# A change to a kernel

A Trainium2 kernel in raw Bass. Each change is traced through the code before it is run; then its result is given, and at the end why.

## The inputs

From the reference program:

~~~python
D_MODEL = 2048
BATCH = 1
SEQ = 512
DEPTH = 1
DEC_BATCH = 8
DEC_SEQ = 8
PAST_LEN = 512
PAGE_SIZE = 128
N_HEADS = 8
HEAD_DIM = 128
D_ATT = N_HEADS * HEAD_DIM
N_KV_HEADS = 2
GROUP = N_HEADS // N_KV_HEADS
IDX_HEADS = 16
IDX_DIM = 64
TOPK_MAX = 256
D_CONV = 1024
CONV_WIDTH = 31
N_META = 16
Q_BLOCK = 128
N_BRANCH = 2
DEEPNORM_ALPHA = (2.0 * DEPTH) ** 0.25
DEEPNORM_BETA = (8.0 * DEPTH) ** -0.25
LN_EPS = 1e-5
NEG = -1e30
IN_SPLITS = (D_ATT, N_KV_HEADS * HEAD_DIM, N_KV_HEADS * HEAD_DIM, IDX_HEADS * IDX_DIM, IDX_DIM,
             IDX_HEADS, D_ATT, 2 * D_CONV, D_CONV, N_BRANCH * D_MODEL)
D_IN = sum(IN_SPLITS)
kernel_name = 'dsa_conformer_gated_hybrid_step'
_drawn_inputs = setup_inputs
def setup_inputs(seed: int = 0) -> dict:
    key = jax.random.key(seed)
    ks = jax.random.split(key, 24)
    n_pages = PAST_LEN // PAGE_SIZE
    n_used = DEC_BATCH * n_pages
    n_phys = (n_used * 5 + 3) // 4
    f32 = jnp.float32
    nrm = lambda k, s: jax.random.normal(k, s, f32)
    page_table = jax.random.permutation(ks[6], n_phys)[:n_used].reshape(DEC_BATCH, n_pages).astype(jnp.int32)
    return {
        'x_prompt': nrm(ks[0], (BATCH, SEQ, D_MODEL)),
        'x_sample': nrm(ks[1], (DEC_BATCH, DEC_SEQ, D_MODEL)),
        'cache_k': nrm(ks[2], (n_phys, PAGE_SIZE, N_KV_HEADS, HEAD_DIM)),
        'cache_v': nrm(ks[3], (n_phys, PAGE_SIZE, N_KV_HEADS, HEAD_DIM)),
        'cache_idx_k': nrm(ks[4], (n_phys, PAGE_SIZE, IDX_DIM)),
        'state_conv': 0.5 * nrm(ks[5], (DEC_BATCH, CONV_WIDTH - 1, D_CONV)),
        'page_table': page_table,
        'meta_tokens': nrm(ks[7], (N_META, D_MODEL)),
        'w_in': nrm(ks[8], (D_MODEL, D_IN)) * D_MODEL ** -0.5,
        'ln_idx_g': 1.0 + 0.05 * nrm(ks[9], (IDX_DIM,)),
        'ln_idx_b': 0.02 * nrm(ks[10], (IDX_DIM,)),
        'w_dw': nrm(ks[11], (CONV_WIDTH, D_CONV)) * CONV_WIDTH ** -0.5,
        'b_dw': 0.02 * nrm(ks[12], (D_CONV,)),
        'ln_conv_g': 1.0 + 0.05 * nrm(ks[13], (D_CONV,)),
        'ln_conv_b': 0.02 * nrm(ks[14], (D_CONV,)),
        'w_att_out': nrm(ks[15], (D_ATT, D_MODEL)) * (D_ATT ** -0.5 * DEEPNORM_BETA),
        'w_conv_out': nrm(ks[16], (D_CONV, D_MODEL)) * (D_CONV ** -0.5 * DEEPNORM_BETA),
        'w_o': nrm(ks[17], (D_MODEL, D_MODEL)) * (D_MODEL ** -0.5 * DEEPNORM_BETA),
        'ln_post_g': 1.0 + 0.05 * nrm(ks[18], (D_MODEL,)),
        'ln_post_b': 0.02 * nrm(ks[19], (D_MODEL,)),
    }
def setup_inputs(seed=0):
    import zlib
    import numpy as np
    out = dict(_drawn_inputs(seed))
    spreads = {}
    factors = {'b_dw': 8.0, 'ln_conv_g': 8.0, 'ln_conv_b': 47.727, 'ln_post_b': 2.917, 'cache_k': 2.939}
    for name, (base, spread) in spreads.items():
        noise = np.random.default_rng([zlib.crc32(name.encode()), seed]).standard_normal(out[name].shape)
        drawn = base * np.exp(spread * noise) if base else spread * noise
        out[name] = __import__('jax').numpy.asarray(drawn.astype(out[name].dtype))
    for name, factor in factors.items():
        out[name] = (out[name] * factor).astype(out[name].dtype)
    return out
~~~

## The kernel

This version passes the check below. Parts that the changes do not touch are left out, as marked.

~~~python
from contextlib import ExitStack
import concourse.bass as bass
import numpy as np
from concourse import mybir
F32 = mybir.dt.float32
F32R = mybir.dt.float32r
I32 = mybir.dt.int32
ALU = mybir.AluOpType
ACT = mybir.ActivationFunctionType
AX_X = mybir.AxisListType.X
ds = bass.ds
P = 128
D = 2048
SEQ = 512
META = 16
LP = SEQ + META
DB = 8
DS = 8
PAST = 512
PAGES = PAST // P
HEADS, DH, KVH = 8, 128, 2
GROUP = HEADS // KVH
IH, IDIM = 16, 64
DC = 1024
CW = 31
TAIL = CW - 1
ALPHA = 2.0 ** 0.25
EPS = 1e-5
TOK = LP + DB * DS
HALF = TOK // 2
OUTT = slice(META, TOK)
OUTW = TOK - META
OUTH = OUTW // 2
YROWS = [P, P, P, P, OUTW - 4 * P]
IQ0 = P
IQW = TOK - IQ0
KC = D // P
TILES = 5
ROWS = [P, P, P, P, TOK - 4 * P]
LAST = LP - 4 * P
LS = PAST + DS
CUT = dict(q=0, kv=1024, iq=1536, ik=2560, za=2640, ga=3664, gb=4688, zc=5712, gt=6736)
MASKED = -3.0e38
TAKEN = -3.4e38
BETWEEN = -3.2e38
FAR = -1.0e32
PAD = 8
TOP_P = min(256, SEQ // 4)
TOP_S = min(256, LS // 4)
EXT = TAIL + LP
UW = EXT + DB * (TAIL + DS)
N_KV, N_IK, N_IQ, N_Q, N_GT, N_ZA, N_CU, N_Z2, N_G2, N_BR, N_WO = 0, 4, 5, 13, 21, 45, 47, 71, 77, 85, 101
# ... lines 53 to 56 left out
N_END = 117
C_OF = N_IQ
GT1 = N_ZA - N_GT
C_ID, C_TRI, C_DIV, C_SLOPE, C_PAD, C_NEW, C_DIV2, C_END = 0, 128, 256, 264, 267, 275, 291, 307
E_DIST, E_DIST4, E_REP, E_END = 0, LP, 2 * LP, 2 * LP + 3 * P
# ... lines 62 to 82 left out
        at = 4 * P + r if r < LAST else PAST + (r - LAST) % DS
        e[r, E_DIST4:E_DIST4 + LP] = k - at
    for half in range(2):
# ... lines 86 to 105 left out
LANDED = landed_after()
def build(nc, x_prompt, x_sample, cache_k, cache_v, cache_idx_k, state_conv, page_table,
# ... lines 108 to 114 left out
    def at(name, shape, dt, offset):
        return nc.alloc_sbuf_tensor_at(name, shape, dt, offset=base + offset)
    XB = KC * TOK * 4
# ... lines 118 to 124 left out
    BL = KC * P * 4
# ... lines 126 to 128 left out
    B0 = W0 + 6 * BL
    HB = 8 * TOK * 4
    xn = at("xn", [P, KC, TOK], F32, B0)
    qT = at("qT", [P, 8, TOK], F32, B0)
    iqT = at("iqT", [P, 8, TOK], F32, B0 + HB)
    zc = at("zc", [P, 8, TOK], F32, B0 + HB)
# ... lines 135 to 148 stand in the diff
    kv = at("kv", [P, TILES, 2 * KVH * DH], F32, R0 + 7104)
    v_new = at("v_new", [DS, DB // 2, KVH * DH], F32, R0 + 7104)
    scores_s = at("scores_s", [P, KVH, LP], F32, R0 + 13120)
    S0 = R0 + 17344
    bias_w = [P, 2 * P, 3 * P, 4 * P, PAD + LP]
    bias_at = [0, P, 3 * P, 6 * P, 10 * P]
    bias = at("bias", [P, sum(bias_w)], F32, S0)
    scores = at("scores", [P, 2, LP], F32, S0 + 7264)
    ikiw = at("ikiw", [P, TILES, IDIM + IH], F32, S0 + 11488)
    tmp_gate = at("tmp_gate", [P, 2, OUTW], F32, S0 + 7264)
# ... lines 159 to 164 stand in the diff
    q_new = at("q_new", [P, KVH, DB, GROUP * DS], F32, S0)
    pT_new = at("pT_new", [DS, 2, P], F32, R0 + 5248)
    U = at("U", [P, 8, UW], F32, R0)
    tmp_lin = at("tmp_lin", [P, 2, TOK], F32, R0 + 27584)
    tmp_tanh = at("tmp_tanh", [P, 2, TOK], F32, R0 + 27584 + 4736)
# ... lines 170 to 174 left out
    both_gates = at("both_gates", [P, KC, 2 * OUTW], F32, B0)
    gate0, gate1 = both_gates[:, :, 0:OUTW], both_gates[:, :, OUTW:]
    M0 = B0 + 2 * XB
    cst = at("cst", [P, C_END], F32, M0)
    ones = at("ones", [P, P], F32, M0 + 1248)
# ... lines 180 to 186 stand in the diff
    state = at("state", [P, 2, DC], F32, M0 + 3488)
    c_acc = at("c_acc", [P, TOK], F32, M0 + 3488)
    c_sum = at("c_sum", [P, TOK], F32, M0 + 3488 + 2368)
    c_rstd = at("c_rstd", [P, TOK], F32, M0 + 3488 + 4736)
    tailT = at("tailT", [P, 8, TAIL + DB * DS], F32, M0 + 3488 + 4736)
    yst = at("yst", [P, TILES, 24], F32, M0 + 3488 + 4736)
    m_tmp = at("m_tmp", [P, 2, OUTW], F32, M0 + 3488)
    ident = cst[:, C_ID:C_ID + P]
# ... lines 195 to 197 left out
    wcol = small[:, 48:56]
# ... lines 199 to 207 left out
    wcol_last = small[:, 125:127]
    with ExitStack() as ctx:
        ps_t = ctx.enter_context(nc.psum_tensor("ps", [P, 8 * 512], F32))
        ps = ps_t[:, :].rearrange("p (b n) -> p b n", b=8)
        def sem(name):
            return ctx.enter_context(nc.semaphore(name))
# ... lines 214 to 218 left out
        consts2_here = sem("consts2_here")
# ... lines 220 to 224 left out
        block_used = sem("block_used")
# ... lines 226 to 229 left out
        kv_ready = sem("kv_ready")
        ikiwT_ready = sem("ikiwT_ready")
        ikiw_out = sem("ikiw_out")
        ikiw_ready = sem("ikiw_ready")
        ik_var = sem("ik_var")
        ik_std = sem("ik_std")
        ik_ready = sem("ik_ready")
        tile_taken = sem("tile_taken")
        turned = sem("turned")
        turned_taken = sem("turned_taken")
# ... lines 240 to 246 stand in the diff
        sums_out = sem("sums_out")
        q_cleared = sem("q_cleared")
        last_scored = sem("last_scored")
        dw_out = sem("dw_out")
        dwT_ready = sem("dwT_ready")
        bias_ready = sem("bias_ready")
# ... lines 253 to 324 left out
        idx_stored = sem("idx_stored")
        iq_new_ready = sem("iq_new_ready")
# ... lines 327 to 336 left out
        O_NEW = [GROUPS + 4, GROUPS + 6]
        PAIRS = GT1 // 2
        assert PAIRS == O_NEW[1]
        HEAD_UNITS = 3 * IH
        STEPS = HEAD_UNITS // 2
# ... lines 342 to 349 stand in the diff
            return 2 if i < TILES - 1 else 4
        def units(s):
            i, h0, nh = groups[s]
            per = nh // 4
# ... lines 354 to 360 left out
        def _(sp):
# ... lines 362 to 370 left out
            def load_tile(n, c0, buf):
                buffer_free(n)
                sp.dma_start(raw[:, buf, :].rearrange("p (k c) -> p k c", k=KC),
                             w_cols(c0).rearrange("(k p) c -> p k c", p=P)).then_inc(raw_here[buf], 16)
            def load_tiles(n0, count, c0, c1=None):
                with sp.Fori(0, count // 2) as i:
                    if c1 is None:
                        load_tile(n0 + i * 2, c0 + i * 256, n0 % 2)
                        load_tile(n0 + 1 + i * 2, c0 + P + i * 256, (n0 + 1) % 2)
                    else:
                        load_tile(n0 + i * 2, c0 + i * P, n0 % 2)
                        load_tile(n0 + 1 + i * 2, c1 + i * P, (n0 + 1) % 2)
# ... lines 383 to 393 left out
            sp.dma_start(cst[:, :], consts).then_inc(consts_here, 16)
# ... lines 395 to 398 left out
            sp.dma_start(raw[:, 0, 0:KC * 80].rearrange("p (k c) -> p k c", k=KC),
                         w_cols(CUT["ik"], width=80).rearrange("(k p) c -> p k c", p=P)).then_inc(raw_here[0], 16)
# ... lines 401 to 408 left out
            def page(b, n):
                return sp.value_load(pages[0:1, b * PAGES + n:b * PAGES + n + 1], min_val=0,
                                     max_val=cache_k.shape[0] - 1)
            def load_idx(b):
                half = slice(64 * (b % 2), 64 * (b % 2) + 64)
# ... lines 414 to 422 stand in the diff
            sp.wait_ge(iw_stored, 16)
            for h in range(IH):
                p0 = 64 * (h % 2) + DS * (h // 2)
                sp.dma_start(wcol[p0:p0 + DS, :], iw_dram[LAST:ROWS[4], h:h + 1].rearrange("(b t) o -> t (b o)", t=DS),
                             allow_slow_non_contiguous=True).then_inc(wcol_here, 16)
            for j in range(IH // 2):
                sp.dma_start(wcol_last[LAST * j:LAST * (j + 1), :], iw_dram[0:LAST, 2 * j:2 * j + 2]
                             ).then_inc(wcol_here, 16)
            load_tile(N_Q, CUT["q"], N_Q % 2)
            sp.wait_ge(kv_ready, TILES)
            for t in range(4):
                for c, o in ((0, k_prompt), (1, v_prompt)):
                    sp.dma_start(o[0, t * P:(t + 1) * P].rearrange("t g d -> t (g d)"),
                                 kv[:, t, 256 * c:256 * c + 256]).then_inc(stored, 16)
                    stores[0] += 1
            for c, o, s in ((0, k_prompt, k_sample), (1, v_prompt, v_sample)):
                sp.dma_start(o[0, 4 * P:LP].rearrange("t g d -> t (g d)"),
                             kv[0:LAST, 4, 256 * c:256 * c + 256]).then_inc(stored, 16)
                sp.dma_start(s.rearrange("b t g d -> (b t) (g d)"),
                             kv[LAST:ROWS[4], 4, 256 * c:256 * c + 256]).then_inc(stored, 16)
                stores[0] += 2
            kv_stores = stores[0]
            sp.wait_ge(ik_ready, TILES)
            for t in range(4):
                sp.dma_start(idx_k_prompt[0, t * P:(t + 1) * P, :], ik_norm[:, t, 0, :]).then_inc(idx_stored, 16)
# ... lines 448 to 460 stand in the diff
                        v = page(4 * half + b, n)
                        sp.dma_start(vpage[:, b, n, :], cache_v[ds(v, 1)].rearrange("a t g d -> (a t) (g d)")
                                     ).then_inc(vpage_here, 16)
            def load_k(k, some=range(4)):
                half, g = divmod(k, KVH)
                for b4 in some:
                    for n in range(PAGES):
                        v = page(4 * half + b4, n)
                        sp.dma_start(kTs[:, b4, n * P:(n + 1) * P],
                                     cache_k[ds(v, 1), g].rearrange("a d t -> (a d) t")).then_inc(kTs_here, 16)
# ... lines 471 to 478 left out
            sp.wait_ge(bias_ready, TILES)
# ... lines 480 to 559 left out
        def _(pool):
            steps = [0]
            def link(ins):
                steps[0] += 1
                ins.then_inc(pool_step, 1)
                pool.wait_ge(pool_step, steps[0])
            def split_lo(n, buf, width=KC * P):
                pool.wait_ge(hi_ready, n + 1)
                nc.gpsimd.tensor_tensor(wlo[:, buf, 0:width], raw[:, buf, 0:width],
                                        whi[:, buf, 0:width].bitcast(F32), ALU.subtract).then_inc(lo_ready, 1)
# ... lines 570 to 576 left out
                                        ).then_inc(first_lo if k < 3 else lo_ready, 1)
            for n in range(1, N_IK):
                split_lo(n, n % 2)
            split_lo(N_IK, 0, KC * 80)
# ... lines 581 to 587 stand in the diff
                for b in range(2):
                    split_lo(N_Q + 2 + b + i * 2, (N_Q + b) % 2)
            split_lo(N_ZA, N_ZA % 2)
            def silu_za(n, j):
                pool.wait_ge(tile_taken, n - C_OF + 3)
# ... lines 593 to 597 left out
                nc.gpsimd.tensor_tensor(q, q, t, ALU.mult).then_inc(za_used, 1)
            def silu_zc(n, j):
                pool.wait_ge(tile_taken, n - C_OF + 3)
# ... lines 601 to 603 left out
                nc.gpsimd.tensor_tensor(lin, t, lin, ALU.add).then_inc(zc_done, 1)
# ... lines 605 to 632 left out
            src, dst = (N_END - 1) % 2, N_END % 2
# ... lines 634 to 639 left out
        def _(act):
            def split_hi(n, buf, landed, width=KC * P, first=False):
                act.wait_ge(raw_here[buf], landed)
                if not first:
                    act.wait_ge(block_used, n - 1)
                nc.scalar.activation(whi[:, buf, 0:width], raw[:, buf, 0:width], ACT.Copy).then_inc(hi_ready, 1)
            def tile_ps(b, width=OUTH):
                return ps[:, 2 * b:2 * b + 2, 0:width]
            def pairs(a):
                return a.rearrange("p (h t) -> p h t", h=2)
            def flat(a, j, cols=OUTT):
                return pairs(a[:, j, cols]) if isinstance(j, int) else \
                    a[:, ds(j, 1), cols].rearrange("p a (h t) -> p (a h) t", h=2)
            def each_pair(n0, count, take):
                with act.Fori(0, count // 2) as i:
                    for b in range(2):
                        n = n0 + b
                        split_hi(n + 1 + i * 2, (n + 1) % 2, LANDED[n + 1] + i * 16)
                        act.wait_ge(block_used, n + 1 + i * 2)
                        take(i, b)
            for k in range(KC):
                act.wait_ge(x_here[min(k, 3 + k // 4)], 16)
                nc.scalar.activation(xhi[:, k, :], xn[:, k, :], ACT.Copy).then_inc(xhi_ready, 1)
# ... lines 663 to 672 left out
            for t in range(TILES):
                if t < 4:
                    act.wait_ge(kv_out, t + 1)
                else:
                    act.wait_ge(block_used, N_IK)
                nc.scalar.activation(kv[0:ROWS[t], t, :], ps[0:ROWS[t], t, :], ACT.Copy).then_inc(kv_ready, 1)
            act.wait_ge(kv_ready, TILES)
            act.sem_inc(tile_taken, 2)
            split_hi(5, 1, LANDED[5])
            act.wait_ge(block_used, N_IK + 1)
            nc.scalar.activation(pairs(ikiwT[:, :]), ps[0:80, 5:7, 0:HALF], ACT.Copy).then_inc(ikiwT_ready, 1)
# ... lines 684 to 740 stand in the diff
                nc.scalar.activation(pairs(tmp_gate[:, b, :]), tile_ps(b), ACT.Tanh, scale=0.5).then_inc(tile_taken, 1)
                act.wait_ge(tile_taken, N_GT - C_OF + b + 3 + i * 2)
                act.dma_start(gates[i * 2 + b], tmp_gate[:, b, :]).then_inc(gate_stored[b], 16)
            def before_pair(s):
                if 1 <= s <= GROUPS:
# ... lines 746 to 748 left out
                    for k in range(4):
                        act.wait_ge(pT_out, 4 * (s - 1) + k + 1)
                        if nh == 8:
                            src, dst = [a.rearrange("p (u t) -> p u t", u=2)[:, :, 0:(i + 1) * P]
                                        for a in (ps[:, 4 + k, :], pT[:, k, :])]
                        else:
                            src, dst = [a[:, 0:(i + 1) * P] for a in (ps[:, 4 + k, :], pT[:, k, :])]
                        nc.scalar.activation(dst, src, ACT.Copy).then_inc(pT_ready, 1)
                if s == O_LAST:
                    act.wait_ge(last_pT_out, 1)
                    nc.scalar.activation(pT[:, 0, :], ps[:, 5, :], ACT.Copy)
                    nc.scalar.activation(pT[0:LAST, 1, 0:P], ps[0:LAST, 6, 0:P], ACT.Copy).then_inc(last_pT_ready, 1)
# ... lines 761 to 766 left out
            def exps(s):
                if s < GROUPS:
                    n = (groups[s][0] + 1) * P
                    for j, (h, count, k, off) in enumerate(units(s)):
                        act.wait_ge(max_ready, count + 1)
                        nc.scalar.activation(probs[:, k, off:off + n], probs[:, k, off:off + n], ACT.Exp,
                                             bias=neg_max[:, j:j + 1], accum_out=exp_sum[:, j:j + 1]
# ... lines 774 to 778 left out
                if s in (S_NEW[1], S_NEW[3]):
                    half = S_NEW.index(s) // 2
                    for g in range(KVH):
                        act.wait_ge(s_max, 2 * half + g + 1)
                        nc.scalar.activation(scores_s[:, g, 0:LS], scores_s[:, g, 0:LS], ACT.Exp,
                                             bias=neg_max[:, g:g + 1], accum_out=exp_sum[:, g:g + 1]).then_inc(s_exp, 1)
# ... lines 785 to 841 left out
            def normed(j):
# ... lines 843 to 846 left out
                nc.scalar.activation(tmp_lin[:, b, META:LP], U[:, j, TAIL + META:EXT], ACT.Identity,
                                     scale=half_g[:, j:j + 1], bias=half_b[:, j:j + 1])
                nc.scalar.activation(tmp_lin[:, b, LP:TOK].rearrange("p (b t) -> p b t", b=DB),
                                     sample_cols(U, j)[:, :, TAIL:], ACT.Identity,
                                     scale=half_g[:, j:j + 1], bias=half_b[:, j:j + 1]).then_inc(lin_ready, 1)
# ... lines 852 to 891 left out
            for r in range(16):
# ... lines 893 to 898 left out
                elif n + 1 < N_END:
                    src, dst = (n + 1) % 2, n % 2
# ... lines 901 to 907 left out
                for t in {1: (0, 1), 2: (2, 3), 3: (4,)}.get(r, ()):
                    rows = YROWS[t]
                    nc.scalar.mul(y[0:rows, t, :], y[0:rows, t, :], ALPHA).then_inc(y_scaled, 1)
            for i, t in enumerate(Y_ORDER):
                rows = YROWS[t]
# ... lines 913 to 915 left out
        def _(dve):
            steps = [0]
            def link(ins):
                steps[0] += 1
                ins.then_inc(dve_step, 1)
                dve.wait_ge(dve_step, steps[0])
# ... lines 922 to 927 left out
            dve.wait_ge(ikiw_ready, 2)
# ... lines 929 to 934 left out
            nc.vector.tensor_scalar(var, var, EPS, None, ALU.add).then_inc(ik_var, 1)
            dve.wait_ge(ik_std, 1)
            link(nc.vector.reciprocal(rs, rs))
            for t in range(TILES):
                r = ROWS[t]
                a = ik_norm[0:r, t, 0, :]
                link(nc.vector.tensor_scalar(a, ikiw[0:r, t, 0:IDIM], mv[0:r, 2 * t:2 * t + 1], rs[0:r, t:t + 1],
                                             ALU.subtract, ALU.mult))
                link(nc.vector.tensor_tensor(a, a, idx_gb[0:r, 0, :], ALU.mult))
                link(nc.vector.tensor_tensor(a, a, idx_gb[0:r, 1, :], ALU.add))
                nc.vector.tensor_copy(ik_norm[0:r, t, 1, :], a).then_inc(ik_ready, 1)
# ... lines 946 to 958 stand in the diff
            def gather(j):
                nc.vector.tensor_copy(iq_last[:, LAST * j:LAST * (j + 1)], iqT[:, j, 4 * P:LP])
                for par in range(2):
                    new = iqT[64 * par:64 * par + 64, j, LP:TOK].rearrange("p (b o t) -> p o b t", o=2, t=DS)
                    for odd in range(2):
# ... lines 964 to 972 stand in the diff
                    nc.vector.tensor_scalar(sc(i), src, w, None, ALU.mult).then_inc(relu_used, 1)
# ... lines 974 to 991 stand in the diff
                    nc.vector.max(top8[0:rows, :], sc(i)).then_inc(topk_step, 1)
                    dve.wait_ge(topk_step, done + 1 + r * 2)
                    nc.vector.memset(wait_carrier, 0.0)
# ... lines 995 to 1011 stand in the diff
            nc.vector.tensor_copy(q_last[:, :].rearrange("p (h t) -> p h t", h=HEADS), qT[:, :, 4 * P:LP]
                                  ).then_inc(q_last_ready, 1)
            for s in range(GROUPS + 1):
                if s >= 1:
# ... lines 1016 to 1245 left out
        def _(pe):
            mm = nc.tensor.matmul
# ... lines 1248 to 1287 left out
            def one_tile(n0, b, i=0, **cols):
                n = n0 + b
                block_ready(n + i * 2)
                pe.wait_ge(tile_taken, n - C_OF + 1 + i * 2)
                if isinstance(n0, int) and N_CU <= n < N_G2 and kind_at(n)[0] in ("ga", "gb"):
                    cols = dict(t0=0, width=HALF)
                tile_block(n % 2, 2 * b, **cols).then_inc(block_used, 1)
            def tile_pair(n0, i, **cols):
                for b in range(2):
                    one_tile(n0, b, i, **cols)
            def tiles(n0, count, **cols):
                turns = count // 4
                if turns:
                    with pe.Fori(0, turns) as i:
                        tile_pair(n0, i * 2, **cols)
                        tile_pair(n0 + 2, i * 2, **cols)
                if count % 4:
                    tile_pair(n0 + 4 * turns, 0, **cols)
            for n in range(2):
# ... lines 1307 to 1318 left out
                ins.then_inc(block_used, 1)
# ... lines 1320 to 1324 left out
            for k in range(KC):
                for m, (b, x) in enumerate(((0, xhi), (0, xlo), (1, xhi))):
                    for half in range(2):
                        ins = mm(ps[0:80, 5 + half, 0:HALF], w[b][:, k, :], x[:, k, half * HALF:(half + 1) * HALF],
                                 start=(k == 0 and m == 0), stop=(k == KC - 1 and m == 2))
            ins.then_inc(block_used, 1)
            pe.wait_ge(consts_here, 16)
            pe.wait_ge(dw_here, 16 * 6)
            for j in range(8):
# ... lines 1334 to 1405 stand in the diff
                    mm(ps[32 * b4:32 * b4 + 32, 4 + g, :], q_new[:, g, 4 * half + b4, :], kTs[:, b4, :],
                       start=True, stop=True)
                for b4 in range(4):
                    b = 4 * half + b4
                    mm(ps[32 * b4:32 * b4 + 32, 6, DS * g:DS * g + DS], q_new[:, g, b, :],
                       kT[:, g, LP + DS * b:LP + DS * b + DS], start=True, stop=True).then_inc(s_logits, 1)
            def before_pair(s):
# ... lines 1413 to 1421 left out
                if s == O_LAST:
# ... lines 1423 to 1425 left out
                    nc.tensor.transpose(ps[0:LAST, 6, 0:P], probs_last[:, 4 * P:LP], ident).then_inc(last_pT_out, 1)
# ... lines 1427 to 1433 left out
            def within_pair(s):
# ... lines 1435 to 1452 left out
                if s == S_LAST:
                    pe.wait_ge(q_last_ready, 1)
                    pe.wait_ge(o_taken, GROUPS)
                    for g in range(KVH):
                        rows = slice(64 * g, 64 * g + 64)
# ... lines 1458 to 1460 left out
                    s4 = bias[0:r, bias_at[4] + PAD:bias_at[4] + PAD + LP]
# ... lines 1462 to 1474 left out
                if s in O_NEW:
# ... lines 1476 to 1479 left out
                    for g in range(KVH):
# ... lines 1481 to 1485 left out
                        for b4 in range(4):
                            rows = slice(32 * b4, 32 * b4 + 32)
                            ins = mm(ps[rows, 7, out], pT_new[:, g, rows], v_new[:, b4, v], start=False, stop=True)
                    ins.then_inc(s_o_out, 1)
                if s in S_NEW:
# ... lines 1491 to 1498 left out
                    if k % 2 == 0:
                        r = ROWS[4]
                        s4 = bias[0:r, bias_at[4] + PAD:bias_at[4] + PAD + LS]
# ... lines 1502 to 1616 left out
~~~

## The check

Each version is built for the chip and then run in the instruction-level simulator with its race detector on. The run must end, and the outputs must be finite and agree with the reference within bounds. A version can fail by a data race, a semaphore race, a deadlock, NaN or inf, wrong values, a read of memory that it has not written, or a refusal by the build. The simulator fills memory that was never written with NaN and refuses most reads of bytes that still belong to an earlier tile.

## Change 1, to the kernel above

~~~diff
--- before.py
+++ after.py
@@ -135,14 +135,12 @@
     vpage = at("vpage", [P, 4, PAGES, 2 * DH], F32, B0 + HB)
     dist_c = at("dist_c", [P, 2 * LP], F32, B0 + HB)
     rep_c = at("rep_c", [P, 3 * P], F32, B0 + HB + 16384)
-    idx_kT = at("idx_kT", [P, DB // 2, PAST], F32, B0)
-    w_sel = at("w_sel", [P, DB, ROWS[4]], F32, B0 + 8192)
-    ik_norm = at("ik_norm", [P, TILES, 2, IDIM], F32, B0 + 10752)
+    idx_kT = at("idx_kT", [P, DB // 2, PAST], F32, B0 + HB + 4224)
+    relus = at("relus", [P, 8, 4 * P], F32, B0)
     dw_rows = at("dw_rows", [CW + 3, DC], F32, B0 + 13312)
     idx_gb = at("idx_gb", [P, 2, IDIM], F32, B0 + 17408)
     R0 = B0 + 2 * HB
     kT = at("kT", [P, KVH, TOK], F32, R0)
-    ikT2 = at("ikT2", [P, LP], F32, B0 + 13312)
     ik_new = at("ik_new", [P, DB * DS], F32, R0 + 4736)
     iq_last = at("iq_last", [P, IH // 2 * LAST], F32, R0 + 5248)
     w_last = at("w_last", [P, 2, ROWS[4]], F32, R0 + 5760)
@@ -159,6 +157,8 @@
     pT = at("pT", [P, GROUP, 4 * P], F32, S0 + 12000)
     bias_s = at("bias_s", [P, LP], F32, S0 + 2048)
     ikiwT = at("ikiwT", [IDIM + IH, TOK], F32, S0 + 17184)
+    ikT2 = at("ikT2", [P, LP], F32, S0 + 15136)
+    w_sel = at("w_sel", [P, DB, ROWS[4]], F32, S0 + 17248)
     o_rows = at("o_rows", [P, KVH * DH], F32, R0 + 13120)
     q_last = at("q_last", [P, HEADS * LAST], F32, R0 + 4736)
     iq_new = at("iq_new", [P, DB // 2, 2, IH // 2 * DS], F32, S0 + 13088)
@@ -180,7 +180,8 @@
     dwT = at("dwT", [P, 8, CW + 3], F32, M0 + 1760)
     small = at("small", [P, 128], F32, M0 + 2848)
     pages = at("pages", [1, DB * PAGES], I32, M0 + 3360)
-    relus = at("relus", [P, 4, 4 * P], F32, M0 + 3488)
+    ik_norm = at("ik_norm", [P, TILES, 2, IDIM], F32, M0 + 3488)
+    few = at("few", [P, 2, LAST + DB // 2 * DS], F32, M0 + 3488 + 4096)
     probs = at("probs", [P, GROUP, 4 * P], F32, M0 + 3488)
     probs_last = at("probs_last", [P, LP], F32, M0 + 3488)
     kTs = at("kTs", [P, DB // 2, PAST], F32, M0 + 3488)
@@ -240,7 +241,11 @@
         iw_stored = sem("iw_stored")
         wcol_here = sem("wcol_here")
         wsel_ready = sem("wsel_ready")
-        idx_here = [sem(f"idx_here{i}") for i in range(4)]
+        idx_here = [sem(f"idx_here{i}") for i in range(DB // 2)]
+        few_out = sem("few_out")
+        few_ready = sem("few_ready")
+        prod_out = sem("prod_out")
+        prod_ready = sem("prod_ready")
         idx_out = sem("idx_out")
         relu_ready = sem("relu_ready")
         relu_used = sem("relu_used")
@@ -342,8 +347,16 @@
         even = [(2 * (k // 3), 1 + k % 3) for k in range(STEPS)]
         odd = [(h + 1, i) for h, i in even]
         head_units = even[:1] + [u for k in range(1, STEPS) for u in (even[k], odd[k - 1])] + odd[-1:]
-        def idx_bank(v):
-            return (2048, 3072, 1024)[v % 3]
+        UNITS_BY = [0, 8, 16, 23, 29, 35, 41, HEAD_UNITS]
+        assert all(head_units[u][0] // 2 <= g + 1 for g in range(6) for u in range(UNITS_BY[g], UNITS_BY[g + 1]))
+        unit_bank = [(4, 5, 6, 7, 1, 3)[u % 6] for u in range(HEAD_UNITS)]
+        unit_bank[HEAD_UNITS - 2] = 2
+        unit_after = [max([k + 1 for k in range(u) if unit_bank[k] == unit_bank[u]], default=0)
+                      for u in range(HEAD_UNITS)]
+        PRODS = 2 + DB
+        PROD_PAIRS = PRODS // 2
+        def few_cols(v):
+            return slice(0, LAST) if v < 2 else slice(LAST + DS * (v // 2 - 1), LAST + DS * (v // 2))
         Y_BANK = 4
         Y_ORDER = (0, 1, 2, 4, 3)
         def y_parts(i):
@@ -414,9 +427,7 @@
                 for n in range(PAGES):
                     v = page(b, n)
                     sp.dma_start(idx_kT[half, b // 2, n * P:(n + 1) * P],
-                                 cache_idx_k[ds(v, 1), :, :].rearrange("a d t -> (a d) t")).then_inc(idx_here[b % 4], 16)
-            for b in range(4):
-                load_idx(b)
+                                 cache_idx_k[ds(v, 1), :, :].rearrange("a d t -> (a d) t")).then_inc(idx_here[b // 2], 16)
             load_tiles(N_IQ, 8, CUT["iq"])
             sp.wait_ge(ikiw_ready, 2)
             sp.dma_start(iw_dram[:, :], ikiw[0:ROWS[4], 4, IDIM:]).then_inc(iw_stored, 16)
@@ -448,13 +459,19 @@
             sp.dma_start(idx_k_prompt[0, 4 * P:LP, :], ik_norm[0:LAST, 4, 0, :]).then_inc(idx_stored, 16)
             sp.dma_start(idx_k_sample.rearrange("b t d -> (b t) d"), ik_norm[LAST:ROWS[4], 4, 0, :]
                          ).then_inc(idx_stored, 16)
-            for b in range(4, DB):
-                load_idx(b)
-            load_tile(N_Q + 1, CUT["q"] + P, (N_Q + 1) % 2)
-            sp.wait_ge(idx_out, HEAD_UNITS + 2 + DB)
-            sp.dma_start(dist_c[:, :], consts2[:, 0:2 * LP]).then_inc(consts2_here, 16)
-            sp.dma_start(rep_c[:, :], consts2[:, E_REP:E_END]).then_inc(consts2_here, 16)
-            load_tiles(N_Q + 2, 6, CUT["q"] + 2 * P)
+            for q in (1, 2):
+                load_tile(N_Q + q, CUT["q"] + q * P, (N_Q + q) % 2)
+            sp.wait_ge(idx_out, HEAD_UNITS)
+            sp.wait_ge(iq_new_ready, IH // 2)
+            for p in range(DB // 2):
+                load_idx(2 * p)
+                load_idx(2 * p + 1)
+                if p == 0:
+                    sp.dma_start(dist_c[:, :], consts2[:, 0:2 * LP]).then_inc(consts2_here, 16)
+                    sp.dma_start(rep_c[:, :], consts2[:, E_REP:E_END]).then_inc(consts2_here, 16)
+                q = p + 3
+                load_tile(N_Q + q, CUT["q"] + q * P, (N_Q + q) % 2)
+            load_tile(N_Q + 7, CUT["q"] + 7 * P, (N_Q + 7) % 2)
             def load_v(half, some=range(4)):
                 for b in some:
                     for n in range(PAGES):
@@ -581,7 +598,7 @@
             with pool.Fori(0, (N_Q + 2 - N_IQ) // 2) as i:
                 for b in range(2):
                     split_lo(N_IQ + b + i * 2, (N_IQ + b) % 2)
-            pool.wait_ge(idx_stored, 16 * 6)
+            pool.wait_ge(relu_used, HEAD_UNITS)
             pool.wait_ge(hi_ready, N_Q + 3)
             nc.gpsimd.memset(qT[:, :, 0:META], 0.0).then_inc(q_cleared, 1)
             with pool.Fori(0, (N_ZA - N_Q - 2) // 2) as i:
@@ -684,57 +701,73 @@
             act.wait_ge(dw_out, 1)
             nc.scalar.activation(dwT[:, :, :], ps[:, 7, 0:8 * (CW + 3)].rearrange("p (j r) -> p j r", j=8), ACT.Copy
                                  ).then_inc(dwT_ready, 1)
-            def take_iq(first):
-                def take(i, b):
-                    j = i * 2 + b + first
-                    dst = iqT[:, j, IQ0:TOK] if isinstance(j, int) else \
-                        iqT[:, ds(j, 1), IQ0:TOK].rearrange("p a t -> p (a t)")
-                    nc.scalar.activation(dst, ps[:, 2 * b, 0:IQW], ACT.Copy).then_inc(tile_taken, 1)
-                return take
-            each_pair(N_IQ, 2, take_iq(0))
+            scale = (IDIM ** -0.5) * (IH ** -0.5)
+            def take_iq(j):
+                act.wait_ge(block_used, N_IQ + j + 1)
+                nc.scalar.activation(iqT[:, j, IQ0:TOK], ps[:, 2 * (j % 2), 0:IQW], ACT.Copy).then_inc(tile_taken, 1)
+            def take_units(u0, u1):
+                for u in range(u0, u1):
+                    n = (head_units[u][1] + 1) * P
+                    act.wait_ge(idx_out, u + 1)
+                    if u >= 8:
+                        act.wait_ge(relu_used, u - 7)
+                    nc.scalar.activation(relus[:, u % 8, 0:n], ps[:, unit_bank[u], 0:n], ACT.Relu, scale=scale
+                                         ).then_inc(relu_ready, 1)
+            def next_hi(n):
+                split_hi(n + 1, (n + 1) % 2, LANDED[n + 1])
+            next_hi(N_IQ)
+            take_iq(0)
             act.wait_ge(ikiw_out, 1)
             nc.scalar.activation(ikiw[:, 0:4, :], ps[:, 5, 0:320].rearrange("p (t c) -> p t c", t=4), ACT.Copy
                                  ).then_inc(ikiw_ready, 1)
             nc.scalar.activation(ikiw[0:ROWS[4], 4, :], ps[0:ROWS[4], 5, 320:400], ACT.Copy).then_inc(ikiw_ready, 1)
-            each_pair(N_IQ + 2, 2, take_iq(2))
+            next_hi(N_IQ + 1)
             act.wait_ge(ik_var, 1)
             nc.scalar.activation(rs, mv.rearrange("p (t c) -> p t c", c=2)[:, :, 1], ACT.Sqrt).then_inc(ik_std, 1)
-            each_pair(N_IQ + 4, 4, take_iq(4))
+            take_iq(1)
+            next_hi(N_IQ + 2)
             act.wait_ge(turned, 1)
-            nc.scalar.activation(kT[:, :, 0:512], ps[:, 4:6, :], ACT.Copy).then_inc(turned_taken, 1)
+            nc.scalar.activation(ikT2[:, 0:512], ps[:, 7, :], ACT.Copy).then_inc(turned_taken, 1)
             act.wait_ge(turned, 2)
-            nc.scalar.activation(kT[:, :, 512:TOK], ps[:, 6, 0:160].rearrange("p (g t) -> p g t", g=2), ACT.Copy
-                                 ).then_inc(turned_taken, 1)
-            act.wait_ge(turned, 3)
-            nc.scalar.activation(ikT2[:, 0:512], ps[:, 7, :], ACT.Copy).then_inc(turned_taken, 1)
-            act.wait_ge(turned, 4)
-            nc.scalar.activation(ikT2[:, 512:LP], ps[:, 2, 0:LAST], ACT.Copy)
-            nc.scalar.activation(ik_new[:, :], ps[:, 2, LAST:80], ACT.Copy).then_inc(turned_taken, 1)
-            scale = (IDIM ** -0.5) * (IH ** -0.5)
-            for u, (h, i) in enumerate(head_units):
-                n = (i + 1) * P
-                act.wait_ge(idx_out, u + 1)
-                if u >= 4:
-                    act.wait_ge(relu_used, u - 3)
-                nc.scalar.activation(relus[:, u % 4, 0:n], ps[:, 4 + u % 4, 0:n], ACT.Relu, scale=scale
-                                     ).then_inc(relu_ready, 1)
-            act.wait_ge(relu_used, HEAD_UNITS)
-            for v in range(2 + DB):
-                n, o = (LP if v < 2 else LS), idx_bank(v)
-                act.wait_ge(idx_out, HEAD_UNITS + v + 1)
-                if v >= 2:
-                    act.wait_ge(sums_out, v - 1)
-                nc.scalar.activation(scores[:, v % 2, 0:n], ps_t[:, o:o + n], ACT.Relu, scale=scale
-                                     ).then_inc(relu_ready, 1)
-            act.wait_ge(sums_out, 2 + DB)
-            nc.scalar.activation(bias[0:ROWS[4], bias_at[4] + PAD:], ps_t[0:ROWS[4], 0:LP], ACT.Copy
-                                 ).then_inc(last_scored, 1)
-            def take_q(i, b):
-                nc.scalar.activation(flat(qT, i * 2 + b), tile_ps(b), ACT.Copy, scale=DH ** -0.5
-                                     ).then_inc(tile_taken, 1)
-            act.wait_ge(idx_stored, 16 * 6)
-            each_pair(N_Q, 8, take_q)
-            act.wait_ge(relu_used, HEAD_UNITS)
+            nc.scalar.activation(ikT2[:, 512:LP], ps[:, 4, 0:LAST], ACT.Copy)
+            nc.scalar.activation(ik_new[:, :], ps[:, 4, LAST:80], ACT.Copy).then_inc(turned_taken, 1)
+            take_iq(2)
+            for g in range(5):
+                take_units(UNITS_BY[g], UNITS_BY[g] + 2)
+                next_hi(N_IQ + 3 + g)
+                take_units(UNITS_BY[g] + 2, UNITS_BY[g + 1])
+                take_iq(3 + g)
+            take_units(UNITS_BY[5], HEAD_UNITS)
+            for q in range(8):
+                n = N_Q + q
+                next_hi(n)
+                if q == 0:
+                    act.wait_ge(relu_used, HEAD_UNITS)
+                    act.wait_ge(idx_stored, 16 * 6)
+                if q == 1:
+                    act.wait_ge(few_out, 1)
+                    nc.scalar.activation(few[:, :, :], ps[:, 6:8, 0:LAST + DB // 2 * DS], ACT.Relu, scale=scale
+                                         ).then_inc(few_ready, 1)
+                if 1 <= q <= PROD_PAIRS:
+                    for v in (2 * q - 2, 2 * q - 1):
+                        act.wait_ge(prod_out, v + 1)
+                        if v >= 2:
+                            act.wait_ge(sums_out, v - 1)
+                        nc.scalar.activation(scores[:, v % 2, 0:512], ps[:, 4 + v % 2, :], ACT.Relu, scale=scale
+                                             ).then_inc(prod_ready, 1)
+                if q == PROD_PAIRS + 1:
+                    act.wait_ge(sums_out, PRODS)
+                    s4 = bias[0:ROWS[4], bias_at[4] + PAD:]
+                    nc.scalar.activation(s4[:, 0:512], ps[0:ROWS[4], 6, :], ACT.Copy).then_inc(last_scored, 1)
+                    nc.scalar.activation(s4[:, 512:], ps[0:ROWS[4], 7, P:P + LAST], ACT.Copy).then_inc(last_scored, 1)
+                if q == 7:
+                    act.wait_ge(turned, 3)
+                    nc.scalar.activation(kT[:, :, 0:512], ps[:, 4:6, :], ACT.Copy).then_inc(turned_taken, 1)
+                    act.wait_ge(turned, 4)
+                    nc.scalar.activation(kT[:, :, 512:TOK], ps[:, 6, 0:160].rearrange("p (g t) -> p g t", g=2), ACT.Copy
+                                         ).then_inc(turned_taken, 1)
+                act.wait_ge(block_used, n + 1)
+                nc.scalar.activation(flat(qT, q), tile_ps(q % 2), ACT.Copy, scale=DH ** -0.5).then_inc(tile_taken, 1)
             def take_gate(i, b):
                 if i:
                     act.wait_ge(gate_stored[b], i * 16)
@@ -946,13 +979,6 @@
             dve.wait_ge(dw_out, 1)
             link(nc.vector.memset(w_sel[:, :, :], 0.0))
             link(nc.vector.memset(w_last[:, :, :], 0.0))
-            dve.wait_ge(wcol_here, 16 * (IH + IH // 2))
-            for b in range(DB):
-                nc.vector.tensor_scalar(w_sel[:, b, LAST + DS * b:LAST + DS * b + DS], cst[:, C_DIV:C_DIV + DS],
-                                        wcol[:, b:b + 1], None, ALU.mult).then_inc(wsel_ready, 1)
-            for par in range(2):
-                nc.vector.tensor_scalar(w_last[:, par, 0:LAST], cst[:, C_DIV2:C_DIV2 + LAST],
-                                        wcol_last[:, par:par + 1], None, ALU.mult).then_inc(wsel_ready, 1)
             def sc(i):
                 rows = P if i < 4 else ROWS[4]
                 return bias[0:rows, bias_at[i]:bias_at[i] + bias_w[i]]
@@ -964,9 +990,8 @@
                         ins = nc.vector.tensor_copy(iq_new[64 * odd:64 * odd + 64, :, par, DS * j:DS * j + DS],
                                                     new[:, odd, :, :])
                 ins.then_inc(iq_new_ready, 1)
-            dve.wait_ge(tile_taken, 8 + 2)
             for u, (h, i) in enumerate(head_units):
-                src = relus[:, u % 4, 0:(i + 1) * P]
+                src = relus[:, u % 8, 0:(i + 1) * P]
                 w = ikiw[:, i, IDIM + h:IDIM + h + 1]
                 dve.wait_ge(relu_ready, u + 1)
                 if h == 0:
@@ -974,18 +999,38 @@
                 else:
                     dve.wait_ge(relu_used, head_units.index((h - 1, i)) + 1)
                     nc.vector.scalar_tensor_tensor(sc(i), src, w, sc(i), ALU.mult, ALU.add).then_inc(relu_used, 1)
-                if i == 3 and 4 <= h < 4 + IH // 2:
-                    gather(h - 4)
+                if i == 3 and h % 2:
+                    gather(h // 2)
+            dve.wait_ge(wcol_here, 16 * (IH + IH // 2))
+            for b in range(DB):
+                nc.vector.tensor_scalar(w_sel[:, b, LAST + DS * b:LAST + DS * b + DS], cst[:, C_DIV:C_DIV + DS],
+                                        wcol[:, b:b + 1], None, ALU.mult).then_inc(wsel_ready, 1)
+            for par in range(2):
+                nc.vector.tensor_scalar(w_last[:, par, 0:LAST], cst[:, C_DIV2:C_DIV2 + LAST],
+                                        wcol_last[:, par:par + 1], None, ALU.mult).then_inc(wsel_ready, 1)
             dve.wait_ge(relu_used, HEAD_UNITS)
             for i in range(1, 4):
                 link(nc.vector.tensor_tensor(sc(i)[:, i * P:(i + 1) * P], sc(i)[:, i * P:(i + 1) * P],
                                              cst[:, C_TRI:C_TRI + P], ALU.add))
             link(nc.vector.tensor_copy(sc(4)[:, 0:PAD], cst[0:ROWS[4], C_PAD:C_PAD + PAD]))
+            def bias_of(i):
+                rows = P if i < 4 else ROWS[4]
+                s = sc(i) if i < 4 else sc(4)[:, PAD:]
+                n = bias_w[i] if i < 4 else LP
+                link(nc.vector.tensor_scalar(s, s, BETWEEN, FAR, ALU.is_ge, ALU.mult))
+                dist = dist_c[0:rows, 0:n] if i < 4 else dist_c[0:rows, LP:LP + n]
+                nc.vector.scalar_tensor_tensor(s, dist, float(-i * P) if i < 4 else 0.0, s, ALU.add, ALU.add
+                                               ).then_inc(bias_ready, 1)
             done = 0
             for i, rounds in ((1, TOP_P // 8), (2, TOP_P // 8), (3, TOP_P // 8), (4, (TOP_S + 6) // 8)):
                 rows = P if i < 4 else ROWS[4]
                 if i == 4:
-                    dve.wait_ge(last_scored, 1)
+                    dve.wait_ge(consts2_here, 32)
+                    for k in range(1, 4):
+                        bias_of(k)
+                    link(nc.vector.tensor_scalar(sc(0), cst[:, C_TRI:C_TRI + P], 1e-6, None, ALU.mult))
+                    nc.vector.tensor_tensor(sc(0), sc(0), dist_c[:, 0:P], ALU.add).then_inc(bias_ready, 1)
+                    dve.wait_ge(last_scored, 2)
                     link(nc.vector.tensor_tensor(sc(4)[:, PAD + 4 * P:], sc(4)[:, PAD + 4 * P:],
                                                  cst[0:ROWS[4], C_NEW:C_NEW + META], ALU.add))
                 with dve.Fori(0, rounds) as r:
@@ -995,17 +1040,7 @@
                     nc.vector.match_replace(sc(i), top8[0:rows, :], sc(i), TAKEN).then_inc(topk_step, 1)
                     dve.wait_ge(topk_step, done + 2 + r * 2)
                 done += 2 * rounds
-            dve.wait_ge(consts2_here, 32)
-            for i in range(1, 5):
-                rows = P if i < 4 else ROWS[4]
-                s = sc(i) if i < 4 else sc(4)[:, PAD:]
-                n = bias_w[i] if i < 4 else LP
-                link(nc.vector.tensor_scalar(s, s, BETWEEN, FAR, ALU.is_ge, ALU.mult))
-                dist = dist_c[0:rows, 0:n] if i < 4 else dist_c[0:rows, LP:LP + n]
-                nc.vector.scalar_tensor_tensor(s, dist, float(-i * P) if i < 4 else 0.0, s, ALU.add, ALU.add
-                                               ).then_inc(bias_ready, 1)
-            link(nc.vector.tensor_scalar(sc(0), cst[:, C_TRI:C_TRI + P], 1e-6, None, ALU.mult))
-            nc.vector.tensor_tensor(sc(0), sc(0), dist_c[:, 0:P], ALU.add).then_inc(bias_ready, 1)
+            bias_of(4)
             dve.wait_ge(bias_ready, TILES)
             dve.wait_ge(tile_taken, N_GT - C_OF + 2)
             dve.wait_ge(dwT_ready, 1)
@@ -1334,72 +1369,98 @@
                 ins = nc.tensor.transpose(ps[:, 7, j * (CW + 3):(j + 1) * (CW + 3)], dw_rows[:, j * P:(j + 1) * P],
                                           cst[0:CW + 3, C_ID:C_ID + CW + 3])
             ins.then_inc(dw_out, 1)
-            tile_pair(N_IQ, 0, t0=IQ0, width=IQW)
+            one_tile(N_IQ, 0, t0=IQ0, width=IQW)
             pe.wait_ge(ikiwT_ready, 1)
             for t in range(TILES):
                 ins = nc.tensor.transpose(ps[0:ROWS[t], 5, 80 * t:80 * t + 80], ikiwT[:, t * P:t * P + ROWS[t]],
                                           cst[0:80, C_ID:C_ID + 80])
             ins.then_inc(ikiw_out, 1)
-            tiles(N_IQ + 2, 6, t0=IQ0, width=IQW)
-            pe.wait_ge(tile_taken, 8 + 2)
-            pe.wait_ge(kv_ready, TILES)
-            pe.wait_ge(ikiw_ready, 2)
-            for g in range(2):
-                for t in range(4):
-                    ins = nc.tensor.transpose(ps[:, 4 + g, t * P:t * P + P], kv[:, t, g * P:g * P + P], ident)
-            ins.then_inc(turned, 1)
-            r = ROWS[4]
-            for g in range(2):
-                ins = nc.tensor.transpose(ps[:, 6, 80 * g:80 * g + 80], kv[0:r, 4, g * P:g * P + P],
-                                          cst[0:r, C_ID:C_ID + r])
-            ins.then_inc(turned, 1)
+            one_tile(N_IQ, 1, t0=IQ0, width=IQW)
+            pe.wait_ge(dwT_ready, 1)
             pe.wait_ge(ik_ready, TILES)
             for t in range(4):
                 ins = nc.tensor.transpose(ps[:, 7, t * P:t * P + P],
                                           ik_norm[:, t, :, :].rearrange("p c d -> p (c d)"), ident)
             ins.then_inc(turned, 1)
-            nc.tensor.transpose(ps[:, 2, 0:80], ik_norm[0:r, 4, :, :].rearrange("p c d -> p (c d)"),
+            r = ROWS[4]
+            nc.tensor.transpose(ps[:, 4, 0:80], ik_norm[0:r, 4, :, :].rearrange("p c d -> p (c d)"),
                                 cst[0:r, C_ID:C_ID + r]).then_inc(turned, 1)
-            pe.wait_ge(turned_taken, 4)
-            for u, (h, i) in enumerate(head_units):
-                n = (i + 1) * P
-                half = slice(64 * (h % 2), 64 * (h % 2) + 64)
-                if u >= 4:
-                    pe.wait_ge(relu_ready, u - 3)
-                mm(ps[:, 4 + u % 4, 0:n], iqT[half, h // 2, i * P:(i + 1) * P], ikT2[half, 0:n], start=True, stop=True
-                   ).then_inc(idx_out, 1)
-            def idx_products(v):
-                o = idx_bank(v)
-                pe.wait_ge(relu_ready, HEAD_UNITS if v < 3 else HEAD_UNITS + v - 2)
+            def idx_units(u0, u1):
+                for u in range(u0, u1):
+                    h, i = head_units[u]
+                    n = (i + 1) * P
+                    half = slice(64 * (h % 2), 64 * (h % 2) + 64)
+                    pe.wait_ge(tile_taken, h // 2 + 1 + 2)
+                    if unit_after[u]:
+                        pe.wait_ge(relu_ready, unit_after[u])
+                    mm(ps[:, unit_bank[u], 0:n], iqT[half, h // 2, i * P:(i + 1) * P], ikT2[half, 0:n],
+                       start=True, stop=True).then_inc(idx_out, 1)
+            one_tile(N_IQ + 2, 0, t0=IQ0, width=IQW)
+            pe.wait_ge(turned_taken, 2)
+            for g in range(5):
+                idx_units(UNITS_BY[g], UNITS_BY[g + 1])
+                one_tile(N_IQ + 2 + (g + 1) // 2 * 2, (g + 1) % 2, t0=IQ0, width=IQW)
+            idx_units(UNITS_BY[5], HEAD_UNITS)
+            def idx_operands(v):
                 if v < 2:
                     half = slice(64 * v, 64 * v + 64)
-                    mm(ps_t[:, o:o + 512], iq_last[half, :], ikT2[half, 0:512], start=True, stop=True)
-                    ins = mm(ps_t[:, o + 512:o + LP], iq_last[half, :], ikT2[half, 512:LP], start=True, stop=True)
-                else:
-                    b = v - 2
-                    half = slice(64 * (b % 2), 64 * (b % 2) + 64)
-                    pe.wait_ge(idx_here[b % 4], 16 * PAGES * (b // 4 + 1))
-                    lhs = iq_new[half, b // 2, :, :].rearrange("p c t -> p (c t)")
-                    mm(ps_t[:, o:o + PAST], lhs, idx_kT[half, b // 2, :], start=True, stop=True)
-                    ins = mm(ps_t[:, o + PAST:o + LS], lhs, ik_new[half, DS * b:DS * b + DS], start=True, stop=True)
-                ins.then_inc(idx_out, 1)
-            pe.wait_ge(wsel_ready, DB + 2)
-            pe.wait_ge(iq_new_ready, IH // 2)
-            idx_products(0)
-            idx_products(1)
-            for v in range(2 + DB):
-                if v % 2 == 0 and v + 2 < 2 + DB:
-                    idx_products(v + 2)
-                    idx_products(v + 3)
-                pe.wait_ge(relu_ready, HEAD_UNITS + v + 1)
-                w = w_last[:, v, :] if v < 2 else w_sel[:, v - 2, :]
-                n = LP if v < 2 else LS
-                mm(ps[0:ROWS[4], 0, :], w, scores[:, v % 2, 0:512], start=(v == 0), stop=(v == 1 + DB))
-                mm(ps[0:ROWS[4], 1, 0:n - 512], w, scores[:, v % 2, 512:n], start=(v == 0), stop=(v == 1 + DB)
-                   ).then_inc(sums_out, 1)
-            pe.wait_ge(last_scored, 1)
-            tiles(N_Q, 8)
+                    return iq_last[half, :], ikT2[half, 0:512], ikT2[half, 512:LP]
+                b = v - 2
+                half = slice(64 * (b % 2), 64 * (b % 2) + 64)
+                return (iq_new[half, b // 2, :, :].rearrange("p c t -> p (c t)"), idx_kT[half, b // 2, :],
+                        ik_new[half, DS * b:DS * b + DS])
+            def idx_products(p):
+                if p:
+                    pe.wait_ge(idx_here[p - 1], 16 * PAGES * 2)
+                    pe.wait_ge(prod_ready, 2 * p)
+                for v in (2 * p, 2 * p + 1):
+                    queries, keys, _ = idx_operands(v)
+                    mm(ps[:, 4 + v % 2, :], queries, keys, start=True, stop=True).then_inc(prod_out, 1)
+            def idx_select(v):
+                return w_last[:, v, :] if v < 2 else w_sel[:, v - 2, :]
+            def idx_sums(p):
+                pe.wait_ge(prod_ready, 2 * p + 2)
+                for v in (2 * p, 2 * p + 1):
+                    mm(ps[0:ROWS[4], 6, :], idx_select(v), scores[:, v % 2, 0:512], start=(v == 0),
+                       stop=(v == PRODS - 1)).then_inc(sums_out, 1)
+            def turn_keys():
+                pe.wait_ge(kv_ready, TILES)
+                pe.wait_ge(last_scored, 2)
+                for g in range(2):
+                    for t in range(4):
+                        ins = nc.tensor.transpose(ps[:, 4 + g, t * P:t * P + P], kv[:, t, g * P:g * P + P], ident)
+                ins.then_inc(turned, 1)
+                for g in range(2):
+                    ins = nc.tensor.transpose(ps[:, 6, 80 * g:80 * g + 80], kv[0:r, 4, g * P:g * P + P],
+                                              cst[0:r, C_ID:C_ID + r])
+                ins.then_inc(turned, 1)
+            for q in range(8):
+                if q == 1:
+                    pe.wait_ge(iq_new_ready, IH // 2)
+                    pe.wait_ge(relu_ready, HEAD_UNITS)
+                    for v in range(PRODS):
+                        queries, _, newest = idx_operands(v)
+                        ins = mm(ps[:, 7 - v % 2, few_cols(v)], queries, newest, start=True, stop=True)
+                    ins.then_inc(few_out, 1)
+                if q >= 2 and q - 2 < PROD_PAIRS:
+                    if q == 2:
+                        pe.wait_ge(wsel_ready, DB + 2)
+                        pe.wait_ge(few_ready, 1)
+                    idx_sums(q - 2)
+                if q >= 1 and q - 1 < PROD_PAIRS:
+                    idx_products(q - 1)
+                if q == 2:
+                    for v in range(PRODS):
+                        n = LAST if v < 2 else DS
+                        mm(ps[0:ROWS[4], 7, P:P + n], idx_select(v), few[:, 1 - v % 2, few_cols(v)], start=(v == 0),
+                           stop=(v == PRODS - 1))
+                if q == 7:
+                    turn_keys()
+                if q == 0:
+                    pe.wait_ge(relu_ready, max(u + 1 for u in range(HEAD_UNITS) if unit_bank[u] == 1))
+                one_tile(N_Q + q - q % 2, q % 2)
             pe.wait_ge(q_cleared, 1)
+            pe.wait_ge(turned_taken, 4)
             def logits_new(k):
                 half, g = divmod(k, KVH)
                 for b4 in range(4):
~~~

### Trace

1. Hunks in order.
- Buffers: `idx_kT` moves to B0+HB+4224; `relus` gets 8 slots at B0, inside `qT`; `ikT2` to S0+15136; `w_sel` to S0+17248; `ik_norm` to M0+3488; new `few` at M0+7584.
- Semaphores: `few_out`, `few_ready`, `prod_out`, `prod_ready` are new; `idx_here` is indexed by `b // 2`.
- Tables: `UNITS_BY`, `unit_bank`, `unit_after`, `few_cols`.
- SP: index loads and constants wait on `idx_out`, `iq_new_ready`; Q tile loads are unrolled.
- Pool: the `qT` memset waits on `relu_used`.
- ACT: iq copies interleave with relu units; `few`, `scores`, `bias`, `kT` copies interleave with Q copies.
- DVE: the wait `tile_taken, 8 + 2` goes; `gather` is retriggered; `w_sel` fill and `bias_of` move.
- PE: unit matmuls interleave with iq tiles; banks 1 to 7 are reassigned; `turn_keys` moves to q = 7.

2. Bytes. HB = 8·592·4 = 18944. `relus` takes 16384, inside `qT`. `idx_kT` spans HB+4224 to HB+12416, after `dist_c` (4224) and before `rep_c` (16384). `ikT2` spans S0+15136 to 17248 and overlaps `ikiwT` (from 17184) by 64 bytes. Is `ikiwT` dead by then? The `ikT2` copies wait on `turned`, raised by PE transposes issued after the `ikiwT` transposes; the first copy ends at byte 17184, and ACT already waited `ikiw_out`. `iq_new` is 2048 bytes from 13088, ending at 15136 exactly. `w_sel` ends at 19808, below the end of `pT` (20192).

3. `relus` against `dw_rows` (B0+13312 to 17408). Slots 6 and 7 overlap it. ACT waited `dw_out` before the `dwT` copy, so the transposes are finished. `idx_gb` starts at 17408, clear of `relus`. The first `qT` write waits `relu_used, HEAD_UNITS`, as does the Pool memset.

4. `w_sel` memset over `ikiwT`. It follows the DVE `ik_norm` loop, behind `dve.wait_ge(ikiw_ready, 2)`, which follows `ikiw_out`. Ordered.

5. Unit order. even = (0,1),(0,2),(0,3),(2,1)…; head_units: u0 = (0,1), u(2k−1) = even[k], u(2k) = odd[k−1], u47 = (15,3). So u1 (0,2), u2 (1,1), u3 (0,3), u4 (1,2), u5 (2,1), u6 (1,3). Before group g PE has issued iq tiles 0 to g+2 (g ≤ 5) and ACT has taken the same ones. Group 0 needs h//2 ≤ 1, `tile_taken` ≥ 4; group 5 holds h = 14, 15, needing 10, given by `take_iq(7)` at the end of g = 4. No cycle: PE's tile 3+g waits `tile_taken` ≥ g+4 and its weights, which `next_hi(N_IQ + 3 + g)` prepares one tile ahead, after only two units.

6. Unit banks. 4,5,6,7,1,3 repeat; iq tiles copy from `ps[:, 2 * (j % 2), 0:IQW]`, banks 0 and 2 (464 columns). The body of `tile_block` is left out. First uses: banks 4 and 7 behind `turned_taken, 2`; bank 5 was read by the `ikiw` copies, with `ik_ready` behind `ikiw_ready`; bank 6 by the `ikiwT` copy (`ikiwT_ready`). u46 uses bank 2 with `unit_after` 0; tile 7 lands there, and u46 = odd[22] = (15,2) waits `tile_taken` ≥ 10. Closed. Pairs of different row halves (u1/u2) land in different banks.

7. Q tiles use banks 0,1 (q even) and 2,3 (q odd). q = 0 waits `relu_ready` ≥ 41 (u40 is the last in bank 1); q = 1 waits 48. Both are covered.

8. `gather(j)` reads `iqT[:, j, 4 * P:LP]`, triggered at unit (2j+1, 3). That unit's matmul waited `tile_taken` ≥ j+3, then `idx_out`, then `relu_ready`; so the removed DVE wait is replaced by a chain. Eight triggers, h = 1…15, give `iq_new_ready` = 8. SP overwrites `iqT` only after `idx_out` 48 and `iq_new_ready` 8, covering PE and DVE readers.

9. `few`. PE writes `ps[:, 7 - v % 2, few_cols(v)]`: v = 0,1 columns 0:16; v = 2,3 16:24; up to v = 8,9 40:48. Even v uses half 0:64 into bank 7, odd v half 64:128 into bank 6 (b%2 = v%2), so row tiles keep separate banks. Each `start=True` clears bits only, and nothing accumulates. All 48 columns are written. ACT copies banks 6:8, so even v is index 1, matching `few[:, 1 - v % 2, …]`. `few` lies 4096 past `ik_norm` (2560 bytes).

10. Products and sums. p = 0 at q = 1 writes banks 4, 5 after `relu_ready` 48. At q = 2, `idx_sums(0)` waits `few_ready` (bank 6 free), `wsel_ready` 10, `prod_ready` 2. `idx_products(p)` waits `prod_ready` 2p and `idx_here[p-1]` = 128, the full count of eight DMAs. ACT rewrites `scores[:, v % 2]` after `sums_out` ≥ v−1, the sum for v−2. No other `start` hits bank 6 between v = 0 and v = 9. Bank 7 columns 128:144 accumulate at q = 2: v = 0 starts, v = 1 adds 16 columns, the rest add 8, as the old bank 1 did. ACT reads it after `sums_out` 10; the Trainium skill's page "TensorE: Matmul & The Clock Gate" states matmuls finish in program order, so that covers the q = 2 group.

11. Liveness of the Q phase. PE q = 2 needs `idx_here[0]`: SP issues it after loads Q1, Q2 and before Q3. The body of `buffer_free` is left out; Q2 was loaded after Q0's buffer was split and needs nothing later than tile Q0. ACT at q = 2 runs `next_hi` for Q3, which needs `block_used` of Q1 and the Q3 load; both precede. At q = 5, `idx_here[3]` precedes the Q6 load. `wsel_ready` needs `wcol_here`, issued early by SP. At q = 6 ACT waits `sums_out` 10, issued at the start of PE q = 6; at q = 7 PE waits `last_scored` 2, ACT waits `turned` 3, 4. Pool's memset precedes `split_lo` of Q2 and needs only `relu_used` 48 and `hi_ready` N_Q+3, from `next_hi` at q = 1.

12. `last_scored` 2 is the full count in both waits. After the loop PE waits `turned_taken, 4`, freeing banks 4 to 6 and giving `kT`. `bias_ready` still totals 5. `sc(4)[:, 0:PAD]` and the ACT copies from PAD touch disjoint bytes.

13. Later aliases. `probs` covers `ik_norm` and `few`: ACT waits `idx_stored` at q = 0, and `few` is read at PE q = 2. `kv` is now read by the transposes at q = 7, while `v_new`, `scores_s`, `o_rows` alias it; `vpage` aliases `idx_kT`; `pT` aliases `ikT2`, `w_sel`; `q_new` aliases `bias`. The waits before those writers (lines 471 to 478 and on) are left out. The printed `sp.wait_ge(bias_ready, TILES)` chains through `last_scored` to all index matmuls; `turn_keys` lies outside that chain.

14. Weighing. No printed line shows a race, stall or wrong index. The riskiest new access is u46 in bank 2 over iq tile 7, closed by `pe.wait_ge(tile_taken, h // 2 + 1 + 2)`. The residual risk is an alias of `kv` written in unprinted code before the delayed transposes finish. The version is expected to pass.

Verdict before the run: it passes the check (chance of passing: 62 in 100).

### Result

The version passed the check. It also gave the right result on a Trainium2 chip.

## Why change 1 passed

A near version failed with a data race:

~~~text
PsumBankConflict: PSUM bank conflict (core 0): PE WRITE(ps) and the earlier PE WRITE(ps) both use PSUM bank 7, partitions 0-31, and nothing orders them: the earlier instruction is PE instruction #883 and engine PE is only synchronized with PE instructions through #786. PSUM collision: two Tensor Engine matmuls from different row tiles (stationary operands at SBUF partitions 0 and 64, tiling mode 64x128) write the same PSUM bank quadrant (partitions 0-127 and 0-127) without ordering. The PE array runs different row tiles of one tiling mode concurrently; on trn2 this is NRT error 1004 (PSUM_COLLISION) at 4 or more fp32 columns per matmul and silently wrong sums at 1-2 columns.
[cut]
~~~

From that version to this one:

~~~diff
--- before.py
+++ after.py
@@ -182,5 +182,5 @@
     pages = at("pages", [1, DB * PAGES], I32, M0 + 3360)
     ik_norm = at("ik_norm", [P, TILES, 2, IDIM], F32, M0 + 3488)
-    few = at("few", [P, 2 * LAST + DB * DS], F32, M0 + 3488 + 4096)
+    few = at("few", [P, 2, LAST + DB // 2 * DS], F32, M0 + 3488 + 4096)
     probs = at("probs", [P, GROUP, 4 * P], F32, M0 + 3488)
     probs_last = at("probs_last", [P, LP], F32, M0 + 3488)
@@ -357,6 +357,5 @@
         PROD_PAIRS = PRODS // 2
         def few_cols(v):
-            return slice(LAST * v, LAST * v + LAST) if v < 2 else \
-                slice(2 * LAST + DS * (v - 2), 2 * LAST + DS * (v - 1))
+            return slice(0, LAST) if v < 2 else slice(LAST + DS * (v // 2 - 1), LAST + DS * (v // 2))
         Y_BANK = 4
         Y_ORDER = (0, 1, 2, 4, 3)
@@ -748,5 +747,5 @@
                 if q == 1:
                     act.wait_ge(few_out, 1)
-                    nc.scalar.activation(few[:, :], ps[:, 7, 0:2 * LAST + DB * DS], ACT.Relu, scale=scale
+                    nc.scalar.activation(few[:, :, :], ps[:, 6:8, 0:LAST + DB // 2 * DS], ACT.Relu, scale=scale
                                          ).then_inc(few_ready, 1)
                 if 1 <= q <= PROD_PAIRS:
@@ -1442,17 +1441,17 @@
                     for v in range(PRODS):
                         queries, _, newest = idx_operands(v)
-                        ins = mm(ps[:, 7, few_cols(v)], queries, newest, start=True, stop=True)
+                        ins = mm(ps[:, 7 - v % 2, few_cols(v)], queries, newest, start=True, stop=True)
                     ins.then_inc(few_out, 1)
                 if q >= 2 and q - 2 < PROD_PAIRS:
                     if q == 2:
                         pe.wait_ge(wsel_ready, DB + 2)
+                        pe.wait_ge(few_ready, 1)
                     idx_sums(q - 2)
                 if q >= 1 and q - 1 < PROD_PAIRS:
                     idx_products(q - 1)
                 if q == 2:
-                    pe.wait_ge(few_ready, 1)
                     for v in range(PRODS):
                         n = LAST if v < 2 else DS
-                        mm(ps[0:ROWS[4], 7, P:P + n], idx_select(v), few[:, few_cols(v)], start=(v == 0),
+                        mm(ps[0:ROWS[4], 7, P:P + n], idx_select(v), few[:, 1 - v % 2, few_cols(v)], start=(v == 0),
                            stop=(v == PRODS - 1))
                 if q == 7:
~~~

The most fragile place is the loop at `q == 1`, which issues ten small matmuls back to back with no wait between them. `idx_operands` takes the stationary operand from partitions 0 to 63 for even `v` and 64 to 127 for odd `v`, so neighbours belong to different row tiles.

The deciding rule is in the Trainium skill's page "PSUM — Partial Sum Buffer", and the message states it too: different row tiles of one tiling mode must not write one bank and quadrant without ordering; disjoint columns, as here, do not help.

The near version wrote all ten into `ps[:, 7, few_cols(v)]`. The message names bank 7, stationary operands at partitions 0 and 64 and mode 64x128; the pair is likely `v` = 0 and 1 of this loop. With 16 and 8 columns, the message gives error 1004 on trn2 (not run on a chip).

This version writes `ps[:, 7 - v % 2, few_cols(v)]`, so each row tile has its own bank and fills 16 + 4·8 = 48 columns. The reader follows with `few[:, 1 - v % 2, few_cols(v)]`. Since ACT now reads bank 6, `pe.wait_ge(few_ready, 1)` moved ahead of `idx_sums`, whose `start=(v == 0)` matmul writes that bank; the version without that move is not run.

The trace in hindsight. Step 9 decided it: even `v` to bank 7, odd to bank 6, 48 columns. Step 10 closed bank 6 by `few_ready`. Step 14 ranked u46 riskiest; the near run points to the `few` matmuls.

Step 6 is false in "Pairs of different row halves (u1/u2) land in different banks": banks repeat every 6 units, so u0 (head 0) and u6 (head 1) share bank 4. `pe.wait_ge(relu_ready, unit_after[u])` orders them, with value 1, and the trace never tested it.

Step 5 is off by one on the weights of tile 3+g: `next_hi(n)` calls `split_hi(n + 1, ...)`, so `next_hi(N_IQ + 3 + g)` prepares tile 4+g, and tile 3+g was prepared by `next_hi(N_IQ + 2 + g)`, one turn earlier. That is sooner than the trace says, so its finding of no cycle stands.

Steps 6 and 11 rested on the left-out `tile_block` and `buffer_free`. The pass with the race detector and the chip result settle step 13's alias doubts over `kv` and `vpage` for this version.

To carry over. When matmuls whose stationary operands start at partitions 0 and 64 are issued with no wait between them, list the PSUM bank of each: disjoint columns of one bank do not separate them. After moving one half to another bank, find that bank's next writer and the wait that holds it behind the reader.
